# A change to a kernel

A Trainium2 kernel in raw Bass. Each change is traced through the code before it is run; then its result is given, and at the end why.

## The inputs

From the reference program:

~~~python
D_MODEL = 1024
BATCH = 1
SEQ = 512
DEPTH = 2
DEC_BATCH = 1
DEC_SEQ = 256
PAST_LEN = 128
GRID_W = 64
HEAD_DIM = 64
D_MIX = D_MODEL
A_HEADS = 4
A_DIM = A_HEADS * HEAD_DIM
A_LORA_W = 32
A_LORA_A = 32
A_LORA_G = 64
B_HEADS = 8
B_DIM = B_HEADS * HEAD_DIM
NA_KH_MAX = 8
NA_KW = 16
C_DIM = D_MIX - A_DIM - B_DIM
C_GROUPS = C_DIM // HEAD_DIM
HY_ORDER = 2
HY_BANDS = 16
HY_EMB = 1 + 2 * HY_BANDS
HY_FF = 64
HY_FAST_DECAY_PCT = 0.3
HY_SLOW_DECAY_PCT = 1.5
HY_TARGET = 1e-2
D_FF = 2816
NORM_EPS = 1e-5
GN_EPS = 64e-5
A_COLS = 3 * A_DIM + 2 * A_LORA_W + 2 * A_LORA_A + A_LORA_G
B_COLS = 3 * B_DIM
C_COLS = (HY_ORDER + 1) * C_DIM
N_PROJ = A_COLS + B_COLS + C_COLS
kernel_name = 'hybrid_bidir_rwkv7_natten2d_hyena_encoder'
~~~

The reference program's inputs, by name, type and shape:

~~~text
x_prompt: float32 [1, 512, 1024]
x_sample: float32 [1, 256, 1024]
norm_ffn1: float32 [2, 1024]
ffn1_w_in: float32 [2, 1024, 5632]
ffn1_w_out: float32 [2, 2816, 1024]
norm_mix: float32 [2, 1024]
w_in: float32 [2, 1024, 3264]
rwkv_mu: float32 [2, 960]
rwkv_w0: float32 [2, 2, 256]
rwkv_w_up: float32 [2, 2, 32, 256]
rwkv_a0: float32 [2, 2, 256]
rwkv_a_up: float32 [2, 2, 32, 256]
rwkv_g_up: float32 [2, 64, 256]
rwkv_k_k: float32 [2, 256]
rwkv_k_a: float32 [2, 256]
rwkv_r_k: float32 [2, 4, 64]
rwkv_ln_g: float32 [2, 256]
rwkv_ln_b: float32 [2, 256]
na_rpb: float32 [2, 8, 15, 31]
na_out_norm: float32 [2, 512]
hy_conv_w: float32 [2, 3, 768]
hy_conv_b: float32 [2, 768]
hy_ff_w1: float32 [2, 33, 64]
hy_ff_b1: float32 [2, 64]
hy_ff_w2: float32 [2, 64, 64]
hy_ff_b2: float32 [2, 64]
hy_ff_w3: float32 [2, 64, 1024]
hy_sin_freq: float32 [2, 64]
hy_bias: float32 [2, 2, 256]
hy_out_norm: float32 [2, 256]
w_out: float32 [2, 1024, 1024]
norm_ffn2: float32 [2, 1024]
ffn2_w_in: float32 [2, 1024, 5632]
ffn2_w_out: float32 [2, 2816, 1024]
final_norm: float32 [1024]
~~~

## The kernel

This version passes the check below. Parts that the changes do not touch are left out, as marked.

~~~python
from contextlib import ExitStack
import numpy as np
import concourse.bass as bass
from concourse import mybir
F32 = mybir.dt.float32
F32R = mybir.dt.float32r
BF16 = mybir.dt.bfloat16
ACT = mybir.ActivationFunctionType
ALU = mybir.AluOpType
AX = mybir.AxisListType
P = 128
LAYERS = 2
D = 1024
KT = D // P
SEQ, DEC = 512, 256
T = SEQ + DEC
SEGS = [(0, SEQ), (SEQ, DEC)]
HALF = T // 2
FF = 2816
FT = FF // P
HD = 64
GRID = 64
A_DIM, B_DIM, C_DIM = 256, 512, 256
A_TILES, C_TILES, QK_TILES, V_TILES = 8, 6, 8, 4
PROJ_TILES = A_TILES + C_TILES + QK_TILES + V_TILES
OUT_TILES = D // P
FF_BLOCKS = [(0, 8), (8, 8), (16, 6)]
FF_USES = 2 * FT + len(FF_BLOCKS) * OUT_TILES
RAWS, SPLITS = 3, 4
USES = FF_USES + PROJ_TILES + OUT_TILES + FF_USES
CH = 64
CHUNKS = T // CH
HB = CHUNKS // 2
# ... lines 34 to 43 left out
V_OF = [(0, 1), (4, 5), (5, 6), (2, 3)]
# ... lines 45 to 56 left out
SOFF = {}
# ... lines 58 to 70 left out
HWOFF = {"w1": 0, "w2": 64, "w3": 128, "skip": 1152}
# ... lines 72 to 77 left out
class Events:
    def __init__(self, sem, keys):
        self.sem, self.count, self.sent = sem, {k: i + 1 for i, k in enumerate(keys)}, 0
        assert len(self.count) == len(keys)
    def at(self, *key):
        return self.sem, self.count[key]
    def inc(self, *key):
        self.sent += 1
# ... lines 86 to 92 stand in the diff
        ctx.enter_context(nc.sbuf_tensor("fence", [P, 212000], mybir.dt.uint8))
        class Region:
            def __init__(self, at, end):
                self.at, self.end = (at + 31) // 32 * 32, end
            def __call__(self, name, shape, dtype=F32):
                t = nc.alloc_sbuf_tensor_at(name, shape, dtype, offset=self.at)
                self.at += (4 * int(np.prod(shape[1:])) + 31) // 32 * 32
                assert self.at <= self.end, (name, self.at, self.end)
                return t
        LIMIT = 229368
        TILE = 4 * T
        fix = Region(16544, LIMIT)
        x = fix("x", [P, KT, T])
        wring = fix("wring", [P, RAWS, KT, P])
        rstd = fix("rstd", [P, T])
        par = fix("par", [P, NPAR])
# ... lines 109 to 114 stand in the diff
        Z_SPLIT = Z + 2 * KT * TILE
        Z_MIXED = Z_SPLIT + 2 * SPLITS * 4 * KT * P
        Z_AFTER = Z_MIXED + OUT_TILES * TILE
# ... lines 118 to 130 left out
        mixed = nc.alloc_sbuf_tensor_at("mixed", [P, OUT_TILES, T], F32, offset=Z_MIXED)
        rw = Region(Z_MIXED + 2 * TILE, LIMIT)
# ... lines 133 to 174 stand in the diff
        hy = Region(Z, Z_MIXED)
        hcos = hy("hcos", [P, 4, 512])
# ... lines 177 to 192 left out
        hf, hb, af, ab, skipb = [hy2(n, [P, 512]) for n in ["hf", "hb", "af", "ab", "skipb"]]
        hy3 = Region(q_at, LIMIT)
        vt, x1t, yc, ys, zt = [hy3(n, [P, 6, 256]) for n in ["vt", "x1t", "yc", "ys", "zt"]]
        prod = hy3("prod", [P, 4, 256])
        LAG = 3
        ps = ctx.enter_context(nc.psum_tensor("ps", [P, 8, 512], F32))
# ... lines 199 to 202 left out
        s_whi, s_w = sem("w_high_ready"), sem("w_split_ready")
        s_sq, s_acc, s_sum, s_root = sem("norm_squares"), sem("norm_squares_added"), sem("norm_sums"), sem("norm_root")
        s_hhi, s_h, s_rtp, s_rt = sem("h_high_ready"), sem("h_split_ready"), sem("root_turned"), sem("root_by_token")
        s_gu, s_gate, s_up, s_silu, s_mul, s_ahi, s_act = (sem(n) for n in (
            "gate_up_ready", "gate_scaled", "up_scaled", "silu_done", "gated", "act_high_ready", "act_split_ready"))
        s_mhi, s_m, s_fin = sem("mixed_high_ready"), sem("mixed_split_ready"), sem("final_ready")
        s_fo, s_xup = sem("out_product_ready"), sem("x_updated")
        s_pj, s_raw, s_mixd = sem("proj_ready"), sem("raw_copied"), sem("raw_mixed")
# ... lines 211 to 217 stand in the diff
        s_zero, s_eps, s_out = sem("pads_zeroed"), sem("eps_set"), sem("stored")
        s_spill, s_back, s_clear = sem("x_spilled"), sem("x_back"), sem("eye_placed")
        L = range(LAYERS)
        DI = [(d, i) for d in range(2) for i in range(2)]
        BATCH = 11
# ... lines 223 to 228 left out
        def k_rp():
# ... lines 230 to 242 left out
                            out += [TAIL_AT[q, s]]
            out += [("chain", 1, s) for s in range(2, 8)]
# ... lines 245 to 251 stand in the diff
                for s in range(BATCH):
                    for f in range(2):
# ... lines 254 to 315 left out
        rp, ra_, rv = (Events(sem(n), layer_keys(k)) for n, k in
# ... lines 317 to 319 left out
        def prm(name, i=0, rows=P):
            c = POFF[name] + i
            return par[0:rows, c:c + 1]
        def cs(name, p0=0, p1=P):
            return cst[p0:p1, COFF[name]:COFF[name] + dict(CCOLS)[name]]
# ... lines 325 to 329 left out
        def bank(b, n=512):
            return ps[:, b, 0:n]
        def units(b):
            return ps[:, b, 0:HALF].rearrange("p (c t) -> p c t", t=CH)
        def wide_units(b):
            return ps[:, b:b + 2, 0:HALF].rearrange("p b (c a t) -> p b c a t", a=2, t=CH)
        def third_units(b):
            return ps[:, b:b + 3, 0:HALF].rearrange("p b (c a t) -> p b c a t", a=3, t=CH)
        def mask_in(m, banks):
            o = COFF["masks"] + CH * m
# ... lines 340 to 345 stand in the diff
            if ft < 4:
                return tab[:, kt, P * ft:P * ft + P]
            return tab[:, kt, 256 * (ft - 4):256 * (ft - 4) + 256:2]
# ... lines 349 to 352 left out
        def quad_columns(ap, g):
            if g < 4:
                return grid(ap[:, 0:SEQ], 8)[:, 16 * g:16 * g + 32, :]
            return grid(ap[:, SEQ:T], 4)
# ... lines 357 to 368 stand in the diff
            return USES * l + [0, FF_USES, FF_USES + PROJ_TILES, FF_USES + PROJ_TILES + OUT_TILES][part]
        def ffn_tile(u):
            for b, (j0, nj) in enumerate(FF_BLOCKS):
# ... lines 372 to 403 left out
        def _(sp):
            def load_tile(n):
                if n >= RAWS:
                    sp.wait_ge(s_w, n - RAWS + 1)
                k = tile_k(n) * P
                sp.dma_start(wring[:, n % RAWS, :, :].rearrange("p k m -> p (k m)")[:, 0:k],
                             wa[n // USES, n % USES][:, 0:k]).then_inc(s_wa[n % RAWS], 16)
            def load_params(l):
                sp.dma_start(par[:, :], par_d[l]).then_inc(s_par, 16)
                sp.dma_start(small[:, :], small_d[l]).then_inc(s_par, 16)
            load_tile(0)
            load_params(0)
            for i in range(2):
                sp.dma_start(x[:, 4 * i:4 * i + 4, :], xT[:, 4 * i:4 * i + 4, :]).then_inc(s_x[i], 16)
            sp.dma_start(cst[:, :], const_d).then_inc(s_const, 16)
            for l in L:
                for u in range(0 if l else 1, FF_USES + 3):
# ... lines 421 to 450 stand in the diff
                sp.dma_start(hwt[:, :], hw_d[l]).then_inc(s_hz, 16)
                for t, n, loaded in ((hz, "z", s_hz), (hdecay, "decay", s_hz), (hcos, "cos", s_hy), (hsin, "sin", s_hy)):
                    flat = t[:, :, :].rearrange("p a b -> p (a b)") if len(t.shape) == 3 else t[:, :]
                    sp.dma_start(flat, hy_d[:, HOFF[n]:HOFF[n] + dict(HCOLS)[n]]).then_inc(loaded, 16)
# ... lines 455 to 461 stand in the diff
            sp.dma_start(outT, hout[:, :, :]).then_inc(s_out, 16)
            sp.wait_ge(s_out, 16)
        @block.gpsimd
        def _(pool):
# ... lines 466 to 472 stand in the diff
                m.then_inc(s_clear, 1)
        @block.tensor
        def _(pe):
            norms = [0]
            gns = [0]
            def mm(out, lhsT, rhs, start=True, stop=True):
                return pe.matmul(out, lhsT, rhs, start=start, stop=stop)
# ... lines 480 to 496 left out
            def ffn(l, f):
# ... lines 498 to 534 left out
            def proj(l, i):
                w = tile_in(use_base(l, 1) + i)
# ... lines 537 to 548 stand in the diff
                    if i == 0 and s == 0:
                        norm()
            def products(b, n, lhs, rhs, lhs2=None, rhs2=None):
                per = HALF // n
# ... lines 553 to 563 left out
            def batch(l, q, s, f):
                i, c0, o, F = q % 2, f * HB, 4 * f, feat[q % 2]
# ... lines 566 to 608 left out
                m.then_inc(*rp.inc(l, "b", q, s, f))
            def lora(l, q, f):
                d, i = divmod(q, 2)
# ... lines 612 to 619 stand in the diff
                    for c, col in chain(d, s - 1):
                        for hd in range(2):
                            r = slice(64 * hd, 64 * hd + 64)
                            m = mm(ps[r, b, (2 * i + col) * CH:(2 * i + col + 1) * CH], trans[d][r, i, c, :],
                                   state[r, i, c, :])
                m.then_inc(*rp.inc(l, "chain", d, s))
            def read(l, d, i, *banks):
                for f in range(2):
                    c0 = f * HB
# ... lines 629 to 643 left out
            def between(l, q, s):
# ... lines 645 to 665 left out
                if q == 3 and s in (4, 5):
# ... lines 667 to 672 left out
                    m.then_inc(*rp.inc(l, "bonus", s - 4))
                if q == 3 and s in (6, 8):
# ... lines 675 to 679 left out
                    lo = SOFF["g_up"] + P * i
# ... lines 681 to 704 stand in the diff
                    for s in range(BATCH):
                        if (q, s) == (2, 7):
                            pe.wait_ge(*rv.at(l, "state", 0, 7))
                        if (q, s) == (2, 10):
                            pe.wait_ge(*rv.at(l, "oread", 0, 1))
                        if (q, s) == (3, 7):
                            pe.wait_ge(*ra_.at(l, "gate", 0))
# ... lines 712 to 741 left out
            def filters(l):
# ... lines 743 to 751 left out
                def taps(p):
                    if p > 1:
                        pe.wait_ge(*hv.at(l, "win", p - 2))
                    for dr in range(2):
                        lo = HWOFF["w3"] + 512 * dr
# ... lines 757 to 831 left out
            def attention(l):
# ... lines 833 to 875 left out
                        weigh(k - 3)
# ... lines 877 to 885 stand in the diff
                        pe.wait_ge(s_qkc, 8 * l + i - 1)
                    for s, (t0, tn) in enumerate(SEGS):
                        for c in range(KT):
                            m = mm3(bank(2 * (i % 2) + s, tn), w_k(w, c), h_k(c, slice(t0, t0 + tn)), c == 0, c == KT - 1)
                    m.then_inc(s_qk, 1)
                pe.wait_ge(s_qkc, 8 * (l + 1))
# ... lines 892 to 916 left out
            for l in L:
                pe.wait_ge(s_par, 32 * (l + 1))
# ... lines 919 to 932 stand in the diff
            norm()
        @block.scalar
        def _(sa):
            A = sa.activation
# ... lines 937 to 939 left out
            def inverse_root(dst, parts, bias, scale):
                for cols, src in parts:
                    m = A(dst[:, cols], src, ACT.Ln, bias=bias, scale=scale)
                m.then_inc(s_astep, 1)
                steps[0] += 1
                sa.wait_ge(s_astep, steps[0])
                return A(dst, dst, ACT.Exp, scale=-0.5)
            def use_log_exp():
                sa.preload_act_table_set("natural_log_exp_and_others")
# ... lines 949 to 951 left out
            def split_to(n):
                while split[0] <= min(n, LAYERS * USES - 1):
                    t = split[0]
                    sa.wait_ge(s_wa[t % RAWS], 16 * (t // RAWS + 1))
                    if t >= SPLITS:
                        sa.wait_ge(*tile_used(t - SPLITS))
                    k = tile_k(t)
                    sa.copy(wh[:, t % SPLITS, 0:k, :], wring[:, t % RAWS, 0:k, :]).then_inc(s_whi, 1)
                    split[0] += 1
# ... lines 961 to 966 left out
            def high_h(gain, c, ready):
                if ready:
                    sa.wait_ge(s_xup, ready)
                A(hh[:, c, :], x[:, c, :], ACT.Copy, scale=prm(gain, c)).then_inc(s_hhi, 1)
# ... lines 971 to 979 left out
            def ffn(l, f, cap):
# ... lines 981 to 1002 left out
            def sigmoids(l, q):
                d, i = divmod(q, 2)
                sa.wait_ge(*rp.at(l, "lora", q, 1))
                if q:
# ... lines 1007 to 1014 stand in the diff
                sa.wait_ge(*rv.at(l, "cum", q))
                A(tmp[:, 0, :], tmp[:, 0, :], ACT.Exp).then_inc(*ra_.inc(l, "expE", q))
                A(tmp[:, 3, :], tmp[:, 2, :], ACT.Exp).then_inc(*ra_.inc(l, "expL", q))
                sa.wait_ge(*ra_.at(l, "expL", q))
                A(tmp[:, 2, :], tmp[:, 2, :], ACT.Exp, scale=-1.0).then_inc(*ra_.inc(l, "expN", q))
            def batch(l, q, s, f):
# ... lines 1021 to 1042 left out
                m.then_inc(*ra_.inc(*k, s, f))
            def osq(l, d, i):
                sa.wait_ge(*rv.at(l, "ocen", d, i))
                A(tmp[:, 2 * i, :], olocal[d][:, i, :, :].rearrange("p c t -> p (c t)"), ACT.Square)\
                    .then_inc(*ra_.inc(l, "osq", d, i))
            def oroot(l, d, i, *banks):
# ... lines 1049 to 1065 stand in the diff
                            if s in ACT_STAGES:
                                batch(l, q, s, f)
# ... lines 1068 to 1094 left out
            def filters(l):
                sa.wait_ge(*hp.at(l, "f1"))
                sa.copy(skipb[:, :], bank(2)).then_inc(*ha.inc(l, "skip"))
                for n in (1, 2):
                    sa.wait_ge(*hv.at(l, f"a{n}"))
                    A(h1[0:64, :], arg[0:64, :], ACT.Sin).then_inc(*ha.inc(l, f"s{n}"))
                for p in range(6):
                    sa.wait_ge(*hv.at(l, "win", p))
                    if p:
                        sa.wait_ge(*hp.at(l, "fabs", p - 1))
# ... lines 1105 to 1119 stand in the diff
                    b = n % SCB
                    sa.wait_ge(s_sm, n + 1)
                    for u in range(4):
                        m = A(sc[:, b, u, :], sc[:, b, u, :], ACT.Exp, bias=nmax[:, b, u:u + 1], accum_out=ssum[:, b, u:u + 1])
                    m.then_inc(s_pr, 1)
# ... lines 1125 to 1159 left out
            for c in range(KT):
                if c % 4 == 0:
                    sa.wait_ge(s_x[c // 4], 16)
                high_h("norm_ffn1", c, 0)
            split_to(1)
# ... lines 1165 to 1187 stand in the diff
                for i in range(4):
# ... lines 1189 to 1204 left out
        def _(ve):
# ... lines 1206 to 1208 left out
            TT, TS, STT = ve.tensor_tensor, ve.tensor_scalar, ve.scalar_tensor_tensor
            M, AD, SU = ALU.mult, ALU.add, ALU.subtract
            def step(ins):
                steps[0] += 1
                ins.then_inc(s_vstep, 1)
                ve.wait_ge(s_vstep, steps[0])
            split = [0]
            def split_to(n):
                while split[0] <= min(n, LAYERS * USES - 1):
                    t = split[0]
                    ve.wait_ge(s_whi, t + 1)
                    k = tile_k(t)
                    TT(wl[:, t % SPLITS, 0:k, :], wring[:, t % RAWS, 0:k, :], wh[:, t % SPLITS, 0:k, :].bitcast(F32), SU)\
                        .then_inc(s_w, 1)
                    split[0] += 1
# ... lines 1224 to 1230 left out
            def low_h(gain, c):
                n = KT * hmade[0] + c
                ve.wait_ge(s_hhi, n + 1)
                STT(hl[:, c, :], x[:, c, :], prm(gain, c), hh[:, c, :].bitcast(F32), M, SU).then_inc(s_h, 1)
                if c == KT - 1:
                    hmade[0] += 1
# ... lines 1237 to 1257 left out
            def ffn(l, f, cap):
# ... lines 1259 to 1288 left out
            def zero_pads(bufs):
                for b in bufs:
                    for c in (0, SEQ + 1, T + 2):
                        m = ve.memset(b[:, c:c + 1], 0.0)
                m.then_inc(s_zero, 1)
            def scale_raw(pi, b):
                for s, (t0, tn) in enumerate(SEGS):
                    ve.wait_ge(s_pj, 2 * pi + s + 1)
                    TT(b[:, 1 + t0 + s:1 + t0 + s + tn], bank(2 * (pi % 2) + s, tn), rstd[:, t0:t0 + tn], M).then_inc(s_raw, 1)
# ... lines 1298 to 1307 stand in the diff
                    else:
                        m = TT(to, src, by, M)
                m.then_inc(s_qkc, 1)
            def shift_mix(l, i, cap):
                pi = 14 * l + i
                split_to(min(use_base(l, 1) + i + 2, cap))
                b = raw[pi % 2]
                scale_raw(pi, b)
                step(TT(nbr[:, :], b[:, 0:T + 1], b[:, 2:T + 3], AD))
                step(TS(nbr[:, :], nbr[:, :], dpar[:, 8 + i:9 + i], None, M))
                for s, (t0, tn) in enumerate(SEGS):
                    m = STT(pa[:, i, t0:t0 + tn], b[:, 1 + t0 + s:1 + t0 + s + tn], dpar[:, i:i + 1],
                            nbr[:, t0 + s:t0 + s + tn], M, AD)
                m.then_inc(s_mixd, 1)
                ve.wait_ge(s_mixd, pi + 1)
# ... lines 1323 to 1335 stand in the diff
                return t.rearrange("p c t -> p (c t)")
            def batch(l, q, s, f):
# ... lines 1338 to 1379 left out
                else:
                    w = wide_units(o)
                    eye = cs("eye").unsqueeze(1).unsqueeze(1).broadcast_to([P, 2, HB // 2, CH])
# ... lines 1383 to 1388 left out
            def cumulate(l, q):
                ve.wait_ge(*ra_.at(l, "sig", q))
                step(TS(tmp[:, 0, :], tmp[:, 0, :], DECAY_SCALE, None, M))
                if q < 2:
                    step(ve.tensor_tensor_scan(tmp[:, 2, :], scanm[:, 0:T], tmp[:, 0, :], 0.0, M, AD))
                else:
                    step(ve.tensor_tensor_scan(tmp[:, 2, ::-1], scanm[:, T:0:-1], tmp[:, 0, ::-1], 0.0, M, AD))
                TT(tmp[:, 0, :], tmp[:, 2, :], tmp[:, 0, :], SU).then_inc(*rv.inc(l, "cum", q))
            def by_chunk(t):
                return t.rearrange("p (c t) -> p c t", t=CH)
            def keys(l, q):
# ... lines 1400 to 1410 left out
            def features(l, q, second):
                d, i = divmod(q, 2)
                F = feat[q % 2]
                if not second:
                    ve.wait_ge(*rv.at(l, "keys", q))
                    ve.wait_ge(*ra_.at(l, "expE", q))
                    TT(F[:, :, ALPHA, :], by_chunk(kk[:, i, :]), by_chunk(tmp[:, 0, :]), M)
                    ve.wait_ge(*ra_.at(l, "expN", q))
                    TT(F[:, :, BETA, :], F[:, :, BETA, :], by_chunk(tmp[:, 2, :]), M).then_inc(*rv.inc(l, "feat_ab", q))
                else:
                    ve.wait_ge(*ra_.at(l, "expL", q))
# ... lines 1422 to 1427 stand in the diff
                    ve.memset(state[:, :, c, :], 0.0)
                for c, col in chain(d, 1):
                    pcol = [p for p, q in chain(d, 0) if q == col][0]
                    m = ve.tensor_copy(state[:, :, c, :], inject[d][:, :, pcol, :])
                m.then_inc(*rv.inc(l, "state", d, 1))
            def state_step(l, d, s, b):
                ve.wait_ge(*rp.at(l, "chain", d, s))
# ... lines 1435 to 1463 left out
            def bonus(l, i):
                ve.wait_ge(*rp.at(l, "bonus", i))
                ve.wait_ge(*rv.at(l, "rk", i))
                for f, (t0, tn) in enumerate(SEGS):
# ... lines 1468 to 1493 stand in the diff
                            batch(l, q, s, f)
                            if f == 0 and q == 2 and s in CHAIN_AT:
# ... lines 1496 to 1506 left out
                        if q < 3 and s in (8, 9):
                            features(l, q + 1, s == 9)
                        if q == 3 and s in (2, 3):
# ... lines 1510 to 1515 stand in the diff
                    if q == 1:
                        first_state(l, 0)
# ... lines 1518 to 1681 left out
            for c in range(KT):
                low_h("norm_ffn1", c)
            split_to(1)
            for m in range(OUT_TILES):
# ... lines 1686 to 1720 stand in the diff
            norm()
            for c in range(KT):
# ... lines 1723 to 1753 left out
    for s, (t0, tn) in enumerate(SEGS):
# ... lines 1755 to 1765 left out
def bias_layout(rpb):
    out = np.full((LAYERS, QUADS, P, 2, 2, KEYS), NEG, np.float32)
    for n, (pair, g0) in enumerate(QUAD_OF):
        for e in range(2):
# ... lines 1770 to 1777 left out
            first = np.clip(qc - 8, 0, GRID - 16)
# ... lines 1779 to 1782 left out
def pack(inputs):
# ... lines 1784 to 1789 left out
    wa, par, small, hw = [], [], [], []
    for l in range(LAYERS):
        def ffn(w_in, w_out):
            t, parts = tiles(w_in), []
            for j0, nj in FF_BLOCKS:
                parts.append(np.stack([t[j0:j0 + nj], t[FT + j0:FT + j0 + nj]], 1).reshape(2 * nj, P, -1))
                o = tiles(w_out[P * j0:P * (j0 + nj)])
                parts.append(np.concatenate([o, np.zeros((OUT_TILES, P, KT * P - o.shape[2]), np.float32)], 2))
            return np.concatenate(parts, 0)
# ... lines 1799 to 1821 left out
    out.update(wa=np.stack(wa), par=np.stack(par), small=np.stack(small),
               const=constants(), hyc=hyena_constants(), hyw=np.stack(hw), bias=bias_layout(a["na_rpb"]))
# ... lines 1824 to 1830 left out
    args.append(nc.dram_tensor("outT", (P, KT, T), F32, kind="ExternalOutput").ap())
# ... lines 1832 to 1835 left out
~~~

## The check

Each version is built for the chip and then run in the instruction-level simulator with its race detector on. The run must end, and the outputs must be finite and agree with the reference within bounds. A version can fail by a data race, a semaphore race, a deadlock, NaN or inf, wrong values, a read of memory that it has not written, or a refusal by the build. The simulator fills memory that was never written with NaN and refuses most reads of bytes that still belong to an earlier tile.

## Change 1, to the kernel above

~~~diff
--- before.py
+++ after.py
@@ -86,7 +86,8 @@
         assert self.count[key] == self.sent, (key, self.count[key], self.sent)
         return self.sem, 1
 def build(nc, xT, wa, par_d, small_d, const_d, hy_d, hw_d, bias_d, outT):
-    v_rows = nc.dram_tensor("v_rows", (LAYERS, SEQ, B_DIM), F32).ap()
+    v_rows = nc.dram_tensor("v_rows", (LAYERS, T, B_DIM), F32).ap()
+    cqk = nc.dram_tensor("conv_q_k", (LAYERS, C_TILES + QK_TILES, P, T), F32).ap()
     with ExitStack() as ctx:
         def sem(name):
             return ctx.enter_context(nc.semaphore(name))
@@ -109,6 +110,7 @@
         dpar = fix("dpar", [P, 20])
         eps = fix("eps", [P, 3])
         rtok = fix("rtok", [P, 6])
+        pc = [fix(f"pc{d}", [P, 2, CHUNKS]) for d in range(2)]
         small = fix("small", [P, NSMALL])
         cst = fix("cst", [P, NCONST])
         Z = fix.at
@@ -133,42 +135,48 @@
         kk = rw("kk", [P, 2, T])
         ksum = rw("ksum", [P, 2, T])
         vtok = rw("vtok", [P, 2, CHUNKS, CH])
+        assert rw.at == Z_AFTER
         pa = rw("pa", [P, A_TILES, T])
-        tmp_at = rw.at
-        tmp = rw("tmp", [P, 4, T])
-        rt = Region(tmp_at, rw.at)
+        kap = rw("kap", [P, CHUNKS, CH])
+        rt = Region(rw.at, LIMIT)
+        sq_b, sq_c, ktok, Mrk = [rw(n, [P, CHUNKS, CH]) for n in ["sq_b", "sq_c", "ktok", "Mrk"]]
+        btok_Mrb = rw("btok_Mrb", [P, CHUNKS, 2, CH])
+        rt.end = rw.at
         raw = [rt(f"raw{i}", [P, T + 3]) for i in range(2)]
-        nbr = rt("nbr", [P, T + 1])
-        kap, sq_b, sq_c, ktok, Mrk = [rw(n, [P, CHUNKS, CH]) for n in ["kap", "sq_b", "sq_c", "ktok", "Mrk"]]
-        btok_Mrb = rw("btok_Mrb", [P, CHUNKS, 2, CH])
+        STAGES = 3
+        stage = [rt(f"stage{i}", [P, T]) for i in range(STAGES)]
+        nbr = nc.alloc_sbuf_tensor_at("nbr", [P, T + 1], F32, offset=Z_MIXED)
+        vst = nc.alloc_sbuf_tensor_at("vst", [P, 2, 512], F32, offset=Z_MIXED)
+        tmp_at = (LIMIT - 4 * TILE) // 32 * 32
+        tmp = Region(tmp_at, LIMIT)("tmp", [P, 4, T])
+        assert rw.at <= tmp_at
+        scanm = nc.alloc_sbuf_tensor_at("scanm", [P, T + 1], BF16, offset=Z_MIXED + 4096)
         xs = Region(16544, 16544 + KT * TILE)
         feat = [xs(f"feat{b}", [P, CHUNKS, 4, CH]) for b in range(2)]
         rb = Region(Z, Z_MIXED)
-        trans, inject, query, olocal = [[rb(f"{n}{d}", [P, 2, CHUNKS, CH]) for d in range(2)]
-                                        for n in ["trans", "inject", "query", "olocal"]]
-        state = rb("state", [P, 2, CHUNKS, CH])
+        per_d = lambda d: [rb(f"{n}{d}", [P, 2, CHUNKS, CH]) for n in ["trans", "inject", "query", "olocal"]]
+        first = per_d(0)
         NR = rb("NR", [P, CHUNKS, 3, CH])
         Q = rb("Q", [P, CHUNKS, 2, CH])
         M2X = rb("M2X", [P, CHUNKS, 2, CH])
         sq_a = rb("sq_a", [P, CHUNKS, CH])
-        pc = [rb(f"pc{d}", [P, 2, CHUNKS]) for d in range(2)]
-        rb.at = (rb.at + 31) // 32 * 32
-        scanm = nc.alloc_sbuf_tensor_at("scanm", [P, T + 1], BF16, offset=rb.at)
-        assert rb.at + 2 * T + 32 <= Z_MIXED
+        DEAD = rb.at
+        second = per_d(1)
+        state = rb("state", [P, 2, CHUNKS, CH])
+        trans, inject, query, olocal = zip(first, second)
         ALPHA, RHO, EYE, BETA = range(4)
         aft = Region(Z_AFTER, LIMIT)
         conv = aft("conv", [P, C_TILES, T])
         q_at = aft.at
         qT = aft("qT", [P, 4, T])
         kT = aft("kT", [P, 4, T])
-        vnat = aft("vnat", [P, 6, 512])
-        hw = Region(q_at, LIMIT)
-        hraw = [hw(f"hraw{i}", [P, T + 3]) for i in range(2)]
-        hnb = hw("hnb", [P, T + 1])
+        vdec = aft("vdec", [P, 2, 512])
+        assert aft.at <= tmp_at
         na = Region(Z, Z_MIXED)
         SCB, BIASES = 3, 4
         bias = na("bias", [P, BIASES, 4, KEYS])
         vwin = na("vwin", [P, 7, 512])
+        assert na.at <= DEAD
         sc = na("sc", [P, SCB, 4, KEYS])
         pT = na("pT", [P, 2, 2, 512])
         rmax, nmax, ssum, rsum = [na(n, [P, SCB, 4]) for n in ["rmax", "nmax", "ssum", "rsum"]]
@@ -211,7 +219,9 @@
         s_qk, s_qkc, s_vc = sem("qkv_ready"), sem("qk_scaled"), sem("v_scaled")
         s_vstep, s_astep = sem("vector_step"), sem("scalar_step")
         s_bias = [sem(f"bias_loaded{i}") for i in range(BIASES)]
-        s_vout, s_vw = sem("v_rows_stored"), sem("v_windows_loaded")
+        s_vst, s_vw = [sem(f"v_rows_stored{i}") for i in range(2)], sem("v_windows_loaded")
+        s_st = [sem(f"tile_stored{i}") for i in range(STAGES)]
+        s_ql, s_cl = sem("q_k_v_loaded"), sem("conv_loaded")
         s_sc, s_sm, s_pr, s_pn = sem("scores_ready"), sem("scores_biased"), sem("exp_done"), sem("probs_normed")
         s_tr, s_tc, s_pv, s_pvc = sem("probs_turned"), [sem(f"turned_copied{a}") for a in range(2)], sem("attn_out"), sem("attn_out_copied")
         s_g1, s_g2, s_g3, s_g4 = sem("gnorm_squares"), sem("gnorm_sums"), sem("gnorm_root"), sem("gnorm_done")
@@ -245,7 +255,7 @@
             return out + [(n, 1, i) for n in ("read", "mean", "var") for i in range(2)]
         ACT_STAGES = (2, 3, 4, 5, 7, 8, 10)
         def k_ra():
-            out = [("kroot", i) for i in range(2)] + [("tanh",)]
+            out = [("tanh",)] + [("kroot", i) for i in range(2)]
             exps = lambda q: [(n, q) for n in ("expE", "expL", "expN")]
             out += [("sig", 0)] + exps(0)
             for q in range(4):
@@ -340,6 +350,8 @@
             return cst[:, o:o + CH].unsqueeze(1).unsqueeze(1).broadcast_to([P, banks, HB // banks, CH])
         def by_bank(t, banks):
             return t.rearrange("p (b c) t -> p b c t", b=banks)
+        def lora_banks(q, f):
+            return (4 * f + 2, 4 * f + 3) if q else (4 + 2 * f, 5 + 2 * f)
         def half_cols(t, i, f):
             return t[:, i, f * HB:(f + 1) * HB, :]
         def table(tab, kt, ft):
@@ -357,12 +369,15 @@
         def v_of(l, hd, g, kt):
             slot = (use_base(l, 1) + A_TILES + C_TILES + QK_TILES + hd // 2) % SPLITS
             v0 = P * slot + HD * (hd % 2)
-            return vwin[:, V_OF[g][kt], v0:v0 + HD] if g < 4 else vnat[:, 4 + kt, v0:v0 + HD]
+            return vwin[:, V_OF[g][kt], v0:v0 + HD] if g < 4 else vdec[:, kt, v0:v0 + HD]
         def chain(d, s):
             out = [(s if d == 0 else 7 - s, 0)]
             if s < 4:
                 out.append((8 + s if d == 0 else 11 - s, 1))
             return out
+        def stored(l, n):
+            per = [len(range(b, C_TILES + QK_TILES, STAGES)) for b in range(STAGES)]
+            return s_st[n % STAGES], 16 * (per[n % STAGES] * l + n // STAGES + 1)
         def x_count(l, part):
             return 112 * l + {0: 0, 2: 48, 1: 64}[part]
         def use_base(l, part):
@@ -421,30 +436,47 @@
                     load_tile(USES * l + u)
                 sp.wait_ge(s_xup, x_count(l, 0) + 48)
                 sp.dma_start(outT, x[:, :, :]).then_inc(s_spill, 16)
-                for u in range(FF_USES + 3, FF_USES + A_TILES + RAWS):
+                for u in range(FF_USES + 3, FF_USES + A_TILES + 5):
                     load_tile(USES * l + u)
-                sp.wait_ge(s_spill, 16 * (l + 1))
-                sp.wait_ge(*rv.at(l, "b", 3, BATCH - 1, 1))
-                sp.dma_start(x[:, :, :], outT).then_inc(s_back, 16)
-                for u in range(FF_USES + A_TILES + RAWS, FF_USES + PROJ_TILES + RAWS):
+                for n in range(C_TILES + QK_TILES):
+                    if n < C_TILES:
+                        sp.wait_ge(s_mixd, 14 * l + A_TILES + n + 1)
+                    else:
+                        sp.wait_ge(s_qkc, 8 * l + n - C_TILES + 1)
+                    sp.dma_start(cqk[l, n], stage[n % STAGES][:, :]).then_inc(s_st[n % STAGES], 16)
+                    load_tile(USES * l + FF_USES + A_TILES + 5 + n)
+                for u in range(FF_USES + A_TILES + 5 + C_TILES + QK_TILES, FF_USES + PROJ_TILES + RAWS):
                     load_tile(USES * l + u)
-                for tt in range(4):
+                for tt in range(6):
                     sp.wait_ge(s_vc, 6 * l + tt + 1)
-                    sp.dma_start(v_rows[l, P * tt:P * tt + P, :], vnat[:, tt, :]).then_inc(s_vout, 16)
+                    sp.dma_start(v_rows[l, P * tt:P * tt + P, :], vst[:, tt % 2, :]).then_inc(s_vst[tt % 2], 16)
+                for i in range(STAGES):
+                    n = C_TILES + QK_TILES - STAGES + i
+                    sp.wait_ge(*stored(l, n))
+                for i in range(2):
+                    sp.wait_ge(s_vst[i], 48 * (l + 1))
                 def load_bias(k):
                     n = QUADS * l + k
                     if k >= BIASES:
                         sp.wait_ge(s_sm, n - BIASES + 1)
                     sp.dma_start(bias[:, n % BIASES, :, :].rearrange("p u k -> p (u k)"), bias_d[l, k])\
                         .then_inc(s_bias[n % BIASES], 16)
-                sp.wait_ge(s_vc, 6 * (l + 1))
-                for k in range(BIASES):
+                sp.wait_ge(*rv.at(l, "b", 3, BATCH - 1, 1))
+                sp.wait_ge(*ra_.at(l, "b", 3, BATCH - 1, 1))
+                q0, k0 = C_TILES, C_TILES + 4
+                sp.dma_start(qT[:, :, :], cqk[l, q0:q0 + 4].rearrange("n p t -> p n t")).then_inc(s_ql, 16)
+                sp.dma_start(kT[:, :, :], cqk[l, k0:k0 + 4].rearrange("n p t -> p n t")).then_inc(s_ql, 16)
+                load_bias(0)
+                sp.dma_start(vdec[:, :, :], v_rows[l, SEQ:T].rearrange("(n p) e -> p n e", p=P)).then_inc(s_ql, 16)
+                for k in range(1, BIASES):
                     load_bias(k)
-                sp.wait_ge(s_vout, 64 * (l + 1))
                 for t in (0, 1, 2, 3, 4, 5, 6):
                     c0 = V_COLUMN[t]
-                    sp.dma_start(vwin[:, t, :], v_rows[l].rearrange("(r c) e -> c r e", c=GRID)[c0:c0 + 16, :, :])\
+                    sp.dma_start(vwin[:, t, :], v_rows[l, 0:SEQ].rearrange("(r c) e -> c r e", c=GRID)[c0:c0 + 16, :, :])\
                         .then_inc(s_vw, 16)
+                sp.dma_start(conv[:, :, :], cqk[l, 0:C_TILES].rearrange("n p t -> p n t")).then_inc(s_cl, 16)
+                sp.wait_ge(s_spill, 16 * (l + 1))
+                sp.dma_start(x[:, :, :], outT).then_inc(s_back, 16)
                 for k in range(BIASES, QUADS):
                     load_bias(k)
                 sp.wait_ge(s_g4, 6 * l + 4)
@@ -455,7 +487,7 @@
                 sp.dma_start(altrow[:, :], hy_d[0:1, HOFF["altrow"]:HOFF["altrow"] + 512]).then_inc(s_hy, 16)
                 for u in range(FF_USES + PROJ_TILES + RAWS, USES):
                     if l + 1 < LAYERS and u == USES - FF_USES // 2:
-                        sp.wait_ge(s_h, 8 * 4 * (l + 1))
+                        sp.wait_ge(s_h, 8 * 3 * (l + 1))
                         load_params(l + 1)
                     load_tile(USES * l + u)
             sp.wait_ge(s_fin, 1)
@@ -466,7 +498,7 @@
             for l in L:
                 pool.wait_ge(s_const, 16)
                 pool.wait_ge(s_spill, 16 * (l + 1))
-                pool.wait_ge(s_h, 8 * (4 * l + 2))
+                pool.wait_ge(s_h, 8 * (3 * l + 2))
                 pool.wait_ge(s_sq, 8 * (3 * l + 2))
                 for t in feat:
                     m = pool.tensor_copy(t[:, :, EYE, :], eye_b(CHUNKS))
@@ -537,12 +569,12 @@
                 pi = 14 * l + i
                 if pi >= 2:
                     pe.wait_ge(s_raw, 2 * (pi - 1))
-                if i in (0, A_TILES):
+                if i == 0:
                     hbase = KT * hmade[0]
                     hmade[0] += 1
                 for s, (t0, tn) in enumerate(SEGS):
                     for c in range(KT):
-                        if i in (0, A_TILES) and s == 0:
+                        if i == 0 and s == 0:
                             pe.wait_ge(s_h, hbase + c + 1)
                         m = mm3(bank(2 * (pi % 2) + s, tn), w_k(w, c), h_k(c, slice(t0, t0 + tn)), c == 0, c == KT - 1)
                     m.then_inc(s_pj, 1)
@@ -612,8 +644,9 @@
                 wr, arow = slice(32 * d, 32 * d + 32), slice(64 + 32 * d, 96 + 32 * d)
                 lo = SOFF["lora"] + P * i
                 t0, tn = SEGS[f]
-                mm(bank(4 * f + 2, tn), small[wr, lo:lo + P], pa[wr, 6, t0:t0 + tn])
-                mm(bank(4 * f + 3, tn), small[arow, lo:lo + P], pa[arow, 6, t0:t0 + tn]).then_inc(*rp.inc(l, "lora", q, f))
+                wb, ab = lora_banks(q, f)
+                mm(bank(wb, tn), small[wr, lo:lo + P], pa[wr, 6, t0:t0 + tn])
+                mm(bank(ab, tn), small[arow, lo:lo + P], pa[arow, 6, t0:t0 + tn]).then_inc(*rp.inc(l, "lora", q, f))
             def chain_step(l, d, s, b):
                 pe.wait_ge(*rv.at(l, "state", d, s - 1))
                 for i in range(2):
@@ -681,24 +714,34 @@
                     for f, (t0, tn) in enumerate(SEGS):
                         m = mm(bank(3 + 4 * f, tn), small[0:64, lo:lo + P], pa[0:64, 7, t0:t0 + tn])
                     m.then_inc(*rp.inc(l, "gate", i))
+            def prepare(l, i):
+                pe.wait_ge(*rv.at(l, "ksq", i))
+                for s, (t0, tn) in enumerate(SEGS):
+                    m = mm(bank(4 + s, tn), cs("blk"), tmp[:, 1, t0:t0 + tn])
+                m.then_inc(*rp.inc(l, "ksq", i))
+                pe.wait_ge(s_rt, l + 1)
+                for f in range(2):
+                    for c in range(HB):
+                        for hd in range(2):
+                            r = slice(64 * hd, 64 * hd + 64)
+                            t0 = (f * HB + c) * CH
+                            m = mm(ps[r, 6 + f, CH * c:CH * c + CH], pa[r, 4 + i, t0:t0 + CH], cs("eye")[r, :])
+                m.then_inc(*rp.inc(l, "vt", i))
+            def conv_proj(l):
+                for tt in range(6):
+                    m = mm(ps[:, 7, tt:tt + 1], rstd[0:1, P * tt:P * tt + P], cs("ones", 0, 1)[:, 0:1])
+                m.then_inc(s_rtp, 1)
+                for i in range(C_TILES):
+                    proj(l, A_TILES + i)
+                    if i in (0, 2):
+                        prepare(l, i // 2)
+                    if i == 4:
+                        pe.wait_ge(*rv.at(l, "vt", 1))
+                        pe.wait_ge(*ra_.at(l, "tanh"))
+                        for f in range(2):
+                            lora(l, 0, f)
+                pe.wait_ge(s_raw, 28 * (l + 1))
             def rwkv(l):
-                blk = cs("blk")
-                for i in range(2):
-                    pe.wait_ge(*rv.at(l, "ksq", i))
-                    for s, (t0, tn) in enumerate(SEGS):
-                        m = mm(bank(s, tn), blk, tmp[:, 1, t0:t0 + tn])
-                    m.then_inc(*rp.inc(l, "ksq", i))
-                    for f in range(2):
-                        for c in range(HB):
-                            for hd in range(2):
-                                r = slice(64 * hd, 64 * hd + 64)
-                                t0 = (f * HB + c) * CH
-                                m = mm(ps[r, 2 + f, CH * c:CH * c + CH], pa[r, 4 + i, t0:t0 + CH], cs("eye")[r, :])
-                    m.then_inc(*rp.inc(l, "vt", i))
-                    pe.wait_ge(*rv.at(l, "kk", i))
-                pe.wait_ge(*ra_.at(l, "tanh"))
-                for f in range(2):
-                    lora(l, 0, f)
                 pe.wait_ge(s_clear, l + 1)
                 for q in range(4):
                     pe.wait_ge(*rv.at(l, "feat", q))
@@ -877,9 +920,6 @@
                 for i in range(4):
                     gnorm()
             def qkv(l):
-                for tt in range(6):
-                    m = mm(ps[:, 7, tt:tt + 1], rstd[0:1, P * tt:P * tt + P], cs("ones", 0, 1)[:, 0:1])
-                m.then_inc(s_rtp, 1)
                 for i in range(QK_TILES):
                     w = tile_in(use_base(l, 1) + A_TILES + C_TILES + i)
                     if i >= 2:
@@ -919,14 +959,14 @@
                 ffn(l, 0)
                 for i in range(A_TILES):
                     proj(l, i)
+                conv_proj(l)
+                qkv(l)
                 rwkv(l)
-                for i in range(C_TILES):
-                    proj(l, A_TILES + i)
-                pe.wait_ge(s_raw, 28 * (l + 1))
-                qkv(l)
+                pe.wait_ge(s_ql, 48 * (l + 1))
                 attention(l)
                 filters(l)
                 pe.wait_ge(*hv.at(l, "kern", 5))
+                pe.wait_ge(s_cl, 16 * (l + 1))
                 hyena(l)
                 mix_out(l)
                 ffn(l, 1)
@@ -1007,8 +1047,9 @@
                     sa.wait_ge(*rv.at(l, "feat", q - 1))
                 w0, a0 = prm("rwkv_w0", q), prm("rwkv_a0", q)
                 for f, (t0, tn) in enumerate(SEGS):
-                    A(tmp[:, 0, t0:t0 + tn], bank(4 * f + 2, tn), ACT.Sigmoid, bias=w0)
-                    m = A(tmp[:, 1, t0:t0 + tn], bank(4 * f + 3, tn), ACT.Sigmoid, bias=a0)
+                    wb, ab = lora_banks(q, f)
+                    A(tmp[:, 0, t0:t0 + tn], bank(wb, tn), ACT.Sigmoid, bias=w0)
+                    m = A(tmp[:, 1, t0:t0 + tn], bank(ab, tn), ACT.Sigmoid, bias=a0)
                 m.then_inc(*ra_.inc(l, "sig", q))
             def exps(l, q):
                 use_log_exp()
@@ -1049,17 +1090,24 @@
                 sa.wait_ge(*rp.at(l, "var", d, i))
                 parts = [(slice(f * HALF, (f + 1) * HALF), bank(banks[f], HALF)) for f in range(2)]
                 inverse_root(tmp[:, 2 * i + 1, :], parts, eps[:, 1:2], 1.0).then_inc(*ra_.inc(l, "oroot", d, i))
+            def kroot(l, i):
+                if i == 0:
+                    use_log_exp()
+                sa.wait_ge(*rv.at(l, "kmax", i))
+                inverse_root(tmp[:, 2, :], [(slice(0, T), tmp[:, 2, :])], eps[:, 2:3], float(HD))\
+                    .then_inc(*ra_.inc(l, "kroot", i))
+            def conv_proj(l, cap):
+                for i in range(C_TILES):
+                    split_to(min(use_base(l, 1) + A_TILES + i + 2, cap))
+                    if i == 0:
+                        sa.wait_ge(s_mixd, 14 * l + A_TILES)
+                        A(pa[0:64, 7, :], pa[0:64, 7, :], ACT.Sigmoid)
+                        A(pa[0:64, 6, :], pa[0:64, 6, :], ACT.Tanh).then_inc(*ra_.inc(l, "tanh"))
+                        sa.wait_ge(s_rtp, l + 1)
+                        sa.copy(rtok[:, :], ps[:, 7, 0:6]).then_inc(s_rt, 1)
+                    if i in (1, 3):
+                        kroot(l, i // 2)
             def rwkv(l):
-                use_log_exp()
-                for i in range(2):
-                    sa.wait_ge(*rv.at(l, "kmax", i))
-                    inverse_root(tmp[:, 2, :], [(slice(0, T), tmp[:, 2, :])], eps[:, 2:3], float(HD))\
-                        .then_inc(*ra_.inc(l, "kroot", i))
-                A(pa[0:64, 7, :], pa[0:64, 7, :], ACT.Sigmoid)
-                A(pa[0:64, 6, :], pa[0:64, 6, :], ACT.Tanh).then_inc(*ra_.inc(l, "tanh"))
-                sa.wait_ge(*rv.at(l, "kk", 1))
-                sigmoids(l, 0)
-                exps(l, 0)
                 for q in range(4):
                     for s in range(BATCH):
                         for f in range(2):
@@ -1105,15 +1153,20 @@
                     A(af[:, :], hf[:, :], ACT.Abs)
                     A(ab[:, :], hb[:, :], ACT.Abs).then_inc(*ha.inc(l, "abs", p))
             def qkv(l, cap):
-                sa.wait_ge(s_rtp, l + 1)
-                sa.copy(rtok[:, :], ps[:, 7, 0:6]).then_inc(s_rt, 1)
                 for i in range(QK_TILES):
                     split_to(min(use_base(l, 1) + A_TILES + C_TILES + i + 2, cap))
+                    if i == 0:
+                        sigmoids(l, 0)
+                    if i == 2:
+                        exps(l, 0)
                 split_to(cap)
                 sa.wait_ge(s_rt, l + 1)
+                sa.wait_ge(s_mixd, 14 * (l + 1))
                 for tt in range(6):
                     sa.wait_ge(s_qk, 14 * l + 8 + tt + 1)
-                    A(vnat[:, tt, :], bank(tt % 2), ACT.Copy, scale=rtok[:, tt:tt + 1]).then_inc(s_vc, 1)
+                    if tt > 1:
+                        sa.wait_ge(s_vst[tt % 2], 48 * l + 16 * (tt // 2))
+                    A(vst[:, tt % 2, :], bank(tt % 2), ACT.Copy, scale=rtok[:, tt:tt + 1]).then_inc(s_vc, 1)
             def attention(l):
                 def exps(k):
                     n = QUADS * l + k
@@ -1165,23 +1218,16 @@
             for m in range(OUT_TILES):
                 square(m, 0)
             for l in L:
-                cap_a = use_base(l, 1) + A_TILES - 1
                 cap_b = use_base(l, 2) - 1
                 norm()
-                ffn(l, 0, cap_a)
+                ffn(l, 0, cap_b)
                 norm()
                 for i in range(A_TILES):
-                    split_to(min(use_base(l, 1) + i + 2, cap_a))
-                sa.wait_ge(s_mixd, 14 * l + A_TILES)
+                    split_to(min(use_base(l, 1) + i + 2, cap_b))
+                conv_proj(l, cap_b)
+                qkv(l, cap_b)
                 rwkv(l)
                 sa.wait_ge(*rv.at(l, "done", 1))
-                split_to(use_base(l, 1) + A_TILES)
-                sa.wait_ge(s_back, 16 * (l + 1))
-                for c in range(KT):
-                    high_h("norm_mix", c, 0)
-                for i in range(A_TILES, A_TILES + C_TILES):
-                    split_to(min(use_base(l, 1) + i + 2, cap_b))
-                qkv(l, cap_b)
                 use_log_exp()
                 attention(l)
                 sa.wait_ge(s_pvc, QUADS * (l + 1))
@@ -1298,10 +1344,11 @@
                 ve.wait_ge(s_raw, 2 * pi + 2)
             def scale_qk(l, i):
                 ve.wait_ge(s_qk, 14 * l + i + 1)
-                dst = qT if i < 4 else kT
+                ve.wait_ge(*stored(l, C_TILES + i - STAGES))
+                dst = stage[(C_TILES + i) % STAGES]
                 scale = HD ** -0.5 if i < 4 else 1.0
                 for s, (t0, tn) in enumerate(SEGS):
-                    src, to, by = bank(2 * (i % 2) + s, tn), dst[:, i % 4, t0:t0 + tn], rstd[:, t0:t0 + tn]
+                    src, to, by = bank(2 * (i % 2) + s, tn), dst[:, t0:t0 + tn], rstd[:, t0:t0 + tn]
                     if i < 4 or s == 0:
                         r = tn // GRID
                         m = STT(columns(to, r), grid(src, r), scale, grid(by, r), M, M)
@@ -1323,13 +1370,15 @@
             def conv_mix(l, i, cap):
                 pi = 14 * l + A_TILES + i
                 split_to(min(use_base(l, 1) + A_TILES + i + 2, cap))
-                b = hraw[pi % 2]
+                b = raw[pi % 2]
                 scale_raw(pi, b)
-                step(TS(hnb[:, :], b[:, 1:T + 2], prm("hy_conv_w", 6 + i), prm("hy_conv_b", i), M, AD))
-                step(STT(hnb[:, :], b[:, 0:T + 1], prm("hy_conv_w", i), hnb[:, :], M, AD))
+                step(TS(nbr[:, :], b[:, 1:T + 2], prm("hy_conv_w", 6 + i), prm("hy_conv_b", i), M, AD))
+                step(STT(nbr[:, :], b[:, 0:T + 1], prm("hy_conv_w", i), nbr[:, :], M, AD))
+                if i >= STAGES:
+                    ve.wait_ge(*stored(l, i - STAGES))
                 for s, (t0, tn) in enumerate(SEGS):
-                    m = STT(conv[:, i, t0:t0 + tn], b[:, 2 + t0 + s:2 + t0 + s + tn], prm("hy_conv_w", 12 + i),
-                            hnb[:, t0 + s:t0 + s + tn], M, AD)
+                    m = STT(stage[i % STAGES][:, t0:t0 + tn], b[:, 2 + t0 + s:2 + t0 + s + tn], prm("hy_conv_w", 12 + i),
+                            nbr[:, t0 + s:t0 + s + tn], M, AD)
                 m.then_inc(s_mixd, 1)
                 ve.wait_ge(s_mixd, pi + 1)
             def flat(t):
@@ -1422,6 +1471,25 @@
                     TT(F[:, :, RHO, :], by_chunk(pa[:, i, :]), by_chunk(tmp[:, 3, :]), M)
                     ve.tensor_copy(pc[d][:, i, :], by_chunk(tmp[:, 3, :])[:, :, CH - 1 if d == 0 else 0])
                     TT(kap[:, :, :], kap[:, :, :], by_chunk(tmp[:, 2, :]), M).then_inc(*rv.inc(l, "feat", q))
+            def key_square(l, i):
+                if i == 0:
+                    step(ve.memset(scanm[:, :], 1.0))
+                    step(ve.memset(scanm[:, 0:T + 1:CH], 0.0))
+                step(TS(tmp[:, 0, :], pa[:, 2 + i, :], prm("rwkv_k_k", i), None, M))
+                TT(tmp[:, 1, :], tmp[:, 0, :], tmp[:, 0, :], M).then_inc(*rv.inc(l, "ksq", i))
+            def key_max(l, i):
+                ve.wait_ge(*rp.at(l, "ksq", i))
+                for s, (t0, tn) in enumerate(SEGS):
+                    m = TS(tmp[:, 2, t0:t0 + tn], bank(4 + s, tn), 1e-24 / HD, None, ALU.max)
+                m.then_inc(*rv.inc(l, "kmax", i))
+                ve.wait_ge(*rp.at(l, "vt", i))
+                for f in range(2):
+                    m = ve.tensor_copy(half_cols(vtok, i, f), units(6 + f))
+                m.then_inc(*rv.inc(l, "vt", i))
+            def key_norm(l, i):
+                ve.wait_ge(*ra_.at(l, "kroot", i))
+                TT(kk[:, i, :], tmp[:, 0, :], tmp[:, 2, :], M).then_inc(*rv.inc(l, "kk", i))
+                ve.wait_ge(*rv.at(l, "kk", i))
             def first_state(l, d):
                 ve.wait_ge(*rv.at(l, "b", 2 * d + 1, BATCH - 1, 1))
                 for c, col in chain(d, 0):
@@ -1468,26 +1536,8 @@
                     m = STT(ksum[:, i, t0:t0 + tn], bank(3 + 4 * f, tn), float(HD), pa[:, 4 + i, t0:t0 + tn], M, M)
                 m.then_inc(*rv.inc(l, "bonus", i))
             def rwkv(l):
-                step(ve.memset(scanm[:, :], 1.0))
-                step(ve.memset(scanm[:, 0:T + 1:CH], 0.0))
-                for i in range(2):
-                    step(TS(tmp[:, 0, :], pa[:, 2 + i, :], prm("rwkv_k_k", i), None, M))
-                    TT(tmp[:, 1, :], tmp[:, 0, :], tmp[:, 0, :], M).then_inc(*rv.inc(l, "ksq", i))
-                    ve.wait_ge(*rp.at(l, "ksq", i))
-                    for s, (t0, tn) in enumerate(SEGS):
-                        m = TS(tmp[:, 2, t0:t0 + tn], bank(s, tn), 1e-24 / HD, None, ALU.max)
-                    m.then_inc(*rv.inc(l, "kmax", i))
-                    ve.wait_ge(*rp.at(l, "vt", i))
-                    for f in range(2):
-                        m = ve.tensor_copy(half_cols(vtok, i, f), units(2 + f))
-                    m.then_inc(*rv.inc(l, "vt", i))
-                    ve.wait_ge(*ra_.at(l, "kroot", i))
-                    TT(kk[:, i, :], tmp[:, 0, :], tmp[:, 2, :], M).then_inc(*rv.inc(l, "kk", i))
-                    ve.wait_ge(*rv.at(l, "kk", i))
-                cumulate(l, 0)
-                keys(l, 0)
-                features(l, 0, False)
-                features(l, 0, True)
+                for n in range(C_TILES + QK_TILES - STAGES, C_TILES + QK_TILES):
+                    ve.wait_ge(*stored(l, n))
                 for q in range(4):
                     for s in range(BATCH):
                         for f in range(2):
@@ -1510,6 +1560,9 @@
                             STT(kk[:, s - 2, :], pa[:, s - 2, :], prm("rwkv_r_k", s - 2), ksum[:, s - 2, :], M, M)\
                                 .then_inc(*rv.inc(l, "rk", s - 2))
                         if q == 3 and s in (4, 5):
+                            if s == 4:
+                                for b in range(2):
+                                    ve.wait_ge(s_vst[b], 48 * (l + 1))
                             onorm(l, 0, s - 4)
                             ve.wait_ge(*rv.at(l, "onorm", 0, s - 4))
                             TT(mixed[:, s - 4, :], mixed[:, s - 4, :], ksum[:, s - 4, :], AD)
@@ -1686,35 +1739,42 @@
                 add_squares(m)
             ve.wait_ge(s_const, 16)
             for l in L:
-                cap_a = use_base(l, 1) + A_TILES - 1
                 cap_b = use_base(l, 2) - 1
                 derive()
                 norm()
-                ffn(l, 0, cap_a)
+                ffn(l, 0, cap_b)
                 zero_pads(raw)
                 norm()
-                ve.wait_ge(s_zero, 2 * l + 1)
+                ve.wait_ge(s_zero, l + 1)
                 for i in range(A_TILES):
-                    shift_mix(l, i, cap_a)
-                rwkv(l)
-                split_to(use_base(l, 1) + A_TILES)
-                ve.wait_ge(s_back, 16 * (l + 1))
-                for c in range(KT):
-                    low_h("norm_mix", c)
-                zero_pads(hraw)
-                ve.wait_ge(s_zero, 2 * l + 2)
+                    shift_mix(l, i, cap_b)
+                key_square(l, 0)
                 for i in range(C_TILES):
                     conv_mix(l, i, cap_b)
+                    if i in (0, 2):
+                        key_max(l, i // 2)
+                    if i in (1, 3):
+                        key_norm(l, i // 2)
+                    if i == 1:
+                        key_square(l, 1)
                 for i in range(QK_TILES):
                     split_to(min(use_base(l, 1) + A_TILES + C_TILES + i + 2, cap_b))
                     scale_qk(l, i)
+                    if i == 1:
+                        cumulate(l, 0)
+                    if i == 2:
+                        keys(l, 0)
+                    if i in (3, 4):
+                        features(l, 0, i == 4)
                 split_to(cap_b)
-                ve.wait_ge(s_qkc, 8 * (l + 1))
-                ve.wait_ge(s_vc, 6 * (l + 1))
+                rwkv(l)
+                ve.wait_ge(s_ql, 48 * (l + 1))
                 attention(l)
                 ve.wait_ge(s_hz, 48 * (l + 1))
                 filters(l)
+                ve.wait_ge(s_cl, 16 * (l + 1))
                 hyena(l)
+                ve.wait_ge(s_back, 16 * (l + 1))
                 mix_out(l)
                 norm()
                 ffn(l, 1, LAYERS * USES)
~~~

### Trace

1. The hunks in the diff's order.
   - `v_rows` grows to T rows; a DRAM scratch `conv_q_k` is added.
   - `pc` moves into `fix`.
   - SBUF is relaid: `kap`, then a shared area with `raw` and three `stage` tiles; `nbr`, `vst` and `scanm` lie over mixed; `tmp` is at the top; `rb` is reordered around DEAD; `vdec` replaces `vnat`.
   - New semaphores: `s_vst`, `s_st`, `s_ql`, `s_cl`. `k_ra` puts tanh first.
   - `lora_banks` uses banks 4-7 for q=0; `stored` is added.
   - SP stores stage tiles, reloads qT, kT, vdec and conv, and brings x back later. `s_h` counts go from 4 to 3 per layer.
   - PE: `prepare` and `lora` move inside `conv_proj`, and qkv precedes rwkv.
   - ACT: `kroot`, tanh, `sigmoids(l, 0)` and `exps(l, 0)` move into the projections.
   - Vector: the key preparation and features of q=0 move there as well.

2. Space. `kk`, `ksum` and `vtok` are two tiles each, starting two tiles above `Z_MIXED`, so `rw.at` is `Z_MIXED` + 8 tiles, which is `Z_AFTER`. The shared area has 6 tiles = 18432 bytes; `raw` takes 2 × 3104 and `stage` 3 × 3072, 15424 in all. `tmp_at` is 217056 and its end 229344, under 229368. `vdec` ends at `Z_AFTER` + 47104. Whether that is below `tmp_at` depends on NPAR, NSMALL and NCONST, which are left out, so the total cannot be formed.

3. The overlay on mixed: `nbr` spans 0-3076, `vst` 0-4096 and `scanm` 4096-5634, all inside the first two tiles (6144). Could `vst` destroy `nbr`? ACT has `sa.wait_ge(s_mixd, 14 * (l + 1))` before the first `vst` write, so the last `nbr` read is over. `onorm` writes mixed[0] after both `s_vst` waits of 48(l+1), three stores per slot at 16 each. The counts match.

4. Event order. Vector sends ksq0, kmax0, vt0, kk0, ksq1, kmax1, vt1, kk1, cum, keys, feat_ab, feat: the old sequence. PE sends ksq, vt, ksq, vt, lora, lora, as before. ACT now sends tanh, kroot0, kroot1, sig0, exps, which the new `k_ra` lists.

5. Weight loading against stage stores. SP loads through proj tile 12, which needs tile 9 split; `shift_mix(7)` splits to 9. At n=0 SP waits for conv 0, which splits tile 10, and loads tile 13. At n=3 it waits for `s_mixd` 14l+12 and loads tile 16, whose slot needs tile 13 split, done at the head of conv 3. At n=13 it loads tile 26 after split 23. Vector at n asks for split 10+n, which SP has loaded by then. No cycle appears.

6. Stage reuse. Per slot the 14 tiles give counts 5, 5, 4, and `stored` multiplies by layer accordingly. Conv i ≥ 3 and every `scale_qk` wait for the tile three back. rwkv waits for the last three before sq_b and its neighbours are overwritten. This closes.

7. PSUM for the preparation. `proj` uses banks 0-3 and `prepare` 4-7. The rtok column in bank 7 is read by ACT before `s_rt`, which PE waits for ahead of the transposes. `prepare(1)` waits for ksq1, sent after Vector has read kmax0 and vt0. `lora` waits for vt1, so banks 4-7 are free. These writes are ordered.

8. `tmp` under the moved q=0 work. Readers: `key_norm(l, 1)` runs `TT(kk[:, i, :], tmp[:, 0, :], tmp[:, 2, :], M)` after conv 3 on Vector. Writer: ACT runs `A(tmp[:, 0, t0:t0 + tn], bank(wb, tn), ACT.Sigmoid, bias=w0)` in `sigmoids(l, 0)`, at i=0 of qkv. The removed ACT block had `sa.wait_ge(*rv.at(l, "kk", 1))` just before `sigmoids(l, 0)`; the new place has none. Does another chain supply that order?

9. The waits ACT meets before that sigmoid, one at a time.
   - `sigmoids` itself waits for lora (0, 1), and the feat wait is under `if q:`, false here. PE issues lora after proj 12, waiting for vt 1 and tanh. vt 1 is sent in `key_max(l, 1)` after conv 2, before kk 1. Proj 12 needs `s_raw` 2(pi-1), which covers raw tiles through conv 2.
   - `split_to` for qkv i=0 reaches tile 16, needing its load and tile 12 used. The load follows conv 3's `s_mixd`, but that increment comes before `key_norm(l, 1)` in Vector's order. Tile 13's split is earlier still.
   - kroot1 was sent by ACT itself; it lets Vector's read start and says nothing of its end.
   So no wait on ACT follows the kk1 read. Tile 17 would depend on conv 4, after that read, but its split comes at i=1, after the sigmoid.

10. As the machine would run it: Vector finishes conv 3, increments `s_mixd`, then multiplies tmp[0] by tmp[2] into kk[1]. From the same increment SP starts a stage store and the load of tile 16, after which ACT copies the weight and writes tmp[0]. The load usually makes the read win, but that is timing. The engines run in parallel and synchronise only through semaphores, as the Trainium skill states in its architecture overview, so read and write of the same bytes are unordered. The values may well be right on the common schedule.

11. The remaining places. The qT, kT and vdec loads follow the last batch events of Vector and ACT; the gate matmuls reading pa[7] are at stages 6 and 8 of q=3, before them. conv is awaited through `s_cl` by PE and Vector. x returns after its own spill and Vector waits for `s_back`. Banks 0 and 1 of the last V tiles are reused by the first rwkv batch; the end of PE's qkv is left out, so that order cannot be settled.

12. Weighing: counts, loads, stage slots and PSUM banks close where the lines are printed. The tmp[0] write-after-read between ACT and Vector lacks an order in every layer, and the race detector does not depend on which access happens first in time. No deadlock or build refusal follows from the printed lines. The forecast is a data race on `tmp`.

Verdict before the run: it fails with a data race (chance of passing: 10 in 100).

### Result

The version failed with a data race.

~~~text
RaceCondition: Single-core race (core 0)
WRITE(tmp_90) without proper synchronization with prior op READ(tmp_90) which is DVE instruction #437, but this WRITE is only synchronized with DVE instructions through #436.
Prior Instruction I-28193 : DVE TensorTensor wait:S[rwkv_activated]>=3 out=[dt.float32@kk_73_set+768:[[1536, 128], [1, 768]]] in=[dt.float32@tmp_90_set:[[3072, 128], [1, 768]], dt.float32@tmp_90_set+1536:[[3072, 128], [1, 768]]] op=AluOpType.mult  update:S[rwkv_vector]++1
Current Instruction I-24880 : ACT Activation wait:S[rwkv_products]>=6 out=[dt.float32@tmp_90_set:[[3072, 128], [1, 512]]] in=[dt.float32@ps_set+2048:[[4096, 128], [1, 512]], dt.float32@par_52_set+32:[[91, 128], [1, 1]], 1, 0] func=ActivationFunctionType.Sigmoid 
~~~

## Trying a fix

Steps 8 and 9 found this fault. The prior READ is the `kk` multiply of `key_norm(l, 1)`, DVE #437, after `rwkv_activated` 3, the second kroot. The WRITE is the first sigmoid of `sigmoids(l, 0)`, whose `rwkv_products` wait of 6 only reaches DVE #436. The dropped kk 1 wait has to return.

~~~diff
--- before.py
+++ after.py
@@ -1157,4 +1157,5 @@
                     split_to(min(use_base(l, 1) + A_TILES + C_TILES + i + 2, cap))
                     if i == 0:
+                        sa.wait_ge(*rv.at(l, "kk", 1))
                         sigmoids(l, 0)
                     if i == 2:
~~~

The kk 1 increment rides on the multiply that reads `tmp`, so the wait orders both sigmoid writes after it in each layer. Vector needs only conv 3 and the second kroot to send it, and ACT has sent that kroot and made the splits of conv 3 before waiting, so no cycle arises. No count or space changes. The open risk is a second race behind this one, such as PSUM banks 0 and 1 between the last V tiles and the first batch. Chance of passing: 83 in 100.

The patched version failed with a data race.

~~~text
PsumBankConflict: PSUM bank conflict (core 0): Activation READ(ps) and the earlier PE WRITE(ps) both use PSUM bank 0, partitions 0-31, and nothing orders them: the earlier instruction is PE instruction #6657 and engine Activation is only synchronized with PE instructions through #6652. Two engines may not access one 2048-byte PSUM bank within the same 32-partition quadrant at the same time, reads included and whether or not their bytes overlap (here partitions 0-127 on PE and 0-127 on Activation): the bank is one single-ported RAM per partition and the hardware does not arbitrate. On trn2 the NEFF runs to completion and NRT reports TRAINIUM_NC_ERROR_TYPE_PSUM_COLLISION (NRT_EXEC_COMPLETED_WITH_ERR, code 1004), a colliding read can return corrupted data and a colliding Activation or DVE write is mostly dropped; measured for every pairing of a PE write, an Activation read or write and a DVE read or write in one block, clean across quadrants and across banks. Order the two with a semaphore wait, or put them on different banks. (neuron-cc's scheduler fences such pairs, in a pass concours
~~~

### A second try, on top of the first

The first fault is gone, and another that it hid now shows. ACT reads PSUM bank 0 while ordered after PE only through #6652; PE #6657, five instructions later, writes that bank. The printed end of the message is cut. The likely pair is the group-norm read of `oroot(l, 1, i)`, ordered by the var event, and the first scores of `attention(l)`. Formerly PE ran the conv projections there, behind `s_h` of an h that ACT and Vector made after `rv` done 1. The change leaves only `pe.wait_ge(s_ql, 48 * (l + 1))`, and SP starts those loads after the last batch events, not after the group norm. PE therefore has to wait for done 1 itself. The same gap may lie before `rwkv(l)`, where no printed PE wait covers ACT's last V reads of banks 0 and 1, so `s_vc` is awaited there.

~~~diff
--- before.py
+++ after.py
@@ -962,5 +962,7 @@
                 conv_proj(l)
                 qkv(l)
+                pe.wait_ge(s_vc, 6 * (l + 1))
                 rwkv(l)
+                pe.wait_ge(*rv.at(l, "done", 1))
                 pe.wait_ge(s_ql, 48 * (l + 1))
                 attention(l)
~~~

ACT already awaits done 1 before attention, so Vector sends it without help from attention, and by then the group-norm reads of PSUM are likely over. The six V copies need finished V products, SP's stores, `s_rt` and the conv tiles' `s_mixd`, none of which waits for this layer's rwkv, so the `s_vc` wait closes no cycle. Neither wait moves a count or a byte. The risks are that the named pair rests on left-out lines, and that a further race, perhaps in the later reloads, is still hidden. Chance of passing: 72 in 100.

The patched version passed the check.

The run confirms the two `pe.wait_ge` lines and the first try's wait as a set; it was not on a chip. It cures both faults and may order more than they need: done 1 is likely later than the last `oroot` read, and `s_vc` may hold back the first batch without need. The pair and the V gap rest on left-out lines, and `s_vc` was not tested alone. "only reaches DVE #436": `rwkv_products` 6 guarantees just `vt` 1; #436 likely comes through tile 16.

## Why change 1 failed

The first rule is the one the Trainium skill's architecture overview states: engines run in parallel, and only semaphores order them. Before the change, `sa.wait_ge(*rv.at(l, "kk", 1))` protected `tmp`; on a chip `kk` could be built from sigmoid values, an outcome that was not run. The second is the Trainium skill's PSUM rule: order two engines by bank and quadrant. For the pair that the second message likely names, PE's `s_h` waits of the first conv projection gave that order.

The trace in hindsight. Steps 8 and 9 decided the first fault: step 8 found the removed wait on `kk` 1, and step 9 ran the waits that ACT meets before the sigmoid. Recounted and holding: tile 16 loaded after `s_mixd` 14l+12, proj 12 covering raw tiles through conv 2, 15424 bytes in the shared area, 47104 for `vdec`. The trace does not ask what orders PE's attention after ACT's PSUM reads, now that PE's wait on `s_h` after rwkv is gone; the second run showed a bank conflict that likely lies there, and the patched version adds a wait. Step 12 says that the PSUM banks close, but step 7 had traced only those of the preparation. Step 2's total and step 11's banks 0 and 1 rested on left-out lines. The race report shows that the build went through, so the `vdec` assertion held. For the V tiles' banks the patched version awaits `s_vc`, so its pass does not tell whether that wait was needed.

To carry over. When a block is moved earlier on one engine, list each wait that stood in front of it, and check that the waits it now has order it after the other engine's last conflicting access: a read or write of bytes that it overwrites, or a write of bytes that it reads. Do the same for the block that now follows the place it left. In PSUM, any access by another engine to the same bank and quadrant conflicts, reads included.
